# A change to a kernel

A Trainium2 kernel in raw Bass. Each change is traced through the code before it is run; then its result is given, and at the end why.

## The inputs

From the reference program:

~~~python
D_MODEL = 1024
BATCH = 1
SEQ = 128
DEPTH = 1
DEC_BATCH = 1
DEC_SEQ = 512
PAST_LEN = 128
GRID_W = 64
POOL_WIDTH = 512
POOL_GROUPS = 4
POOL_GROUP_DIM = POOL_WIDTH // POOL_GROUPS
POOL_WINDOWS = (2, 4, 8, 16)
N_RET_HEADS = 4
RET_DK = 128
RET_DV = 256
RET_QK_WIDTH = N_RET_HEADS * RET_DK
RET_V_WIDTH = N_RET_HEADS * RET_DV
IN_WIDTH = POOL_WIDTH + 2 * RET_QK_WIDTH + 2 * RET_V_WIDTH
RET_CHUNK = 128
N_BRANCHES = 2
N_EXPERTS = 16
EXPERT_FF = 2816
EC_CAPACITY_FACTOR = 2
ROPE_BASE = 10000.0
EPS = 1e-6
kernel_name = "hybrid_pool_retention_ec_moe_diffusion_step"
_drawn_inputs = setup_inputs
def setup_inputs(seed: int = 0) -> dict:
    key = jax.random.key(seed)
    ks = jax.random.split(key, 26)
    f32 = jnp.float32
    nrm = lambda k, shape, s: jax.random.normal(k, shape, f32) * s
    gamma0 = 1.0 - 2.0 ** (-5.0 - np.arange(N_RET_HEADS, dtype=np.float32))
    decay_init = jnp.asarray(np.log(-np.log(gamma0)).astype(np.float32))
    return {
        "x_prompt": nrm(ks[0], (BATCH, SEQ, D_MODEL), 1.0),
        "x_sample": nrm(ks[1], (DEC_BATCH, DEC_SEQ, D_MODEL), 1.0),
        "c": nrm(ks[2], (DEC_BATCH, D_MODEL), 1.0),
        "state_ret": nrm(ks[3], (DEC_BATCH, DEPTH, 2, N_RET_HEADS, RET_DK, RET_DV), 1.0),
        "c_ctx": nrm(ks[4], (D_MODEL,), 1.0),
        "w_ada": nrm(ks[5], (DEPTH, D_MODEL, 6 * D_MODEL), 0.5 * D_MODEL ** -0.5),
        "b_ada": nrm(ks[6], (DEPTH, 6 * D_MODEL), 0.02),
        "norm1_g": 1.0 + nrm(ks[7], (DEPTH, D_MODEL), 0.02),
        "w_in": nrm(ks[8], (DEPTH, D_MODEL, IN_WIDTH), D_MODEL ** -0.5),
        "w_pool": nrm(ks[9], (DEPTH, POOL_GROUPS, POOL_GROUP_DIM, POOL_GROUP_DIM), POOL_GROUP_DIM ** -0.5),
        "pool_scale": 1.0 + nrm(ks[10], (DEPTH, POOL_WIDTH), 0.02),
        "w_pool_out": nrm(ks[11], (DEPTH, POOL_WIDTH, D_MODEL), POOL_WIDTH ** -0.5),
        "ret_decay": decay_init[None, None, :] + nrm(ks[12], (DEPTH, 2, N_RET_HEADS), 0.05),
        "ret_gn_g": 1.0 + nrm(ks[13], (DEPTH, RET_V_WIDTH), 0.02),
        "w_ret_out": nrm(ks[14], (DEPTH, RET_V_WIDTH, D_MODEL), RET_V_WIDTH ** -0.5),
        "w_branch_gate": nrm(ks[15], (DEPTH, D_MODEL, N_BRANCHES * D_MODEL), D_MODEL ** -0.5),
        "b_branch_gate": nrm(ks[16], (DEPTH, N_BRANCHES * D_MODEL), 0.02),
        "w_out": nrm(ks[17], (DEPTH, D_MODEL, D_MODEL), D_MODEL ** -0.5),
        "norm2_g": 1.0 + nrm(ks[18], (DEPTH, D_MODEL), 0.02),
        "w_router": nrm(ks[19], (DEPTH, D_MODEL, N_EXPERTS), D_MODEL ** -0.5),
        "w_exp_gate": nrm(ks[20], (DEPTH, N_EXPERTS, D_MODEL, EXPERT_FF), D_MODEL ** -0.5),
        "w_exp_up": nrm(ks[21], (DEPTH, N_EXPERTS, D_MODEL, EXPERT_FF), D_MODEL ** -0.5),
        "w_exp_down": nrm(ks[22], (DEPTH, N_EXPERTS, EXPERT_FF, D_MODEL), EXPERT_FF ** -0.5),
        "final_norm_g": 1.0 + nrm(ks[23], (D_MODEL,), 0.02),
    }
def setup_inputs(seed=0):
    import zlib
    import numpy as np
    out = dict(_drawn_inputs(seed))
    spreads = {}
    factors = {'pool_scale': 8.0,
     'ret_gn_g': 8.0,
     'b_branch_gate': 8.0,
     'norm2_g': 8.0,
     'final_norm_g': 2.907}
    for name, (base, spread) in spreads.items():
        noise = np.random.default_rng([zlib.crc32(name.encode()), seed]).standard_normal(out[name].shape)
        drawn = base * np.exp(spread * noise) if base else spread * noise
        out[name] = __import__('jax').numpy.asarray(drawn.astype(out[name].dtype))
    for name, factor in factors.items():
        out[name] = (out[name] * factor).astype(out[name].dtype)
    return out
~~~

## The kernel

This version passes the check below. Parts that the changes do not touch are left out, as marked.

~~~python
import numpy as np
import concourse.bass as bass
from concourse import mybir
from contextlib import ExitStack
F32 = mybir.dt.float32
F32R = mybir.dt.float32r
I32 = mybir.dt.int32
U32 = mybir.dt.uint32
ALU = mybir.AluOpType
ACT = mybir.ActivationFunctionType
AX = mybir.AxisListType
P = 128
D = 1024
# ... lines 14 to 16 left out
NT = NS + 1
# ... lines 18 to 23 left out
DV = 256
NE = 16
FF = 2816
C_S, C_P = 2 * L_S // NE, 2 * L_P // NE
CAP = C_S + C_P
GRID_W = 64
EPS = 1e-6
WB = 2048
RAW_T = 3
SPLIT_T = 2
PIECES = 8
# ... lines 35 to 41 stand in the diff
CHUNKS = ((0, 512), (512, 1024), (1024, FH))
EB = 2 * FH
PER = 4
NB = 6 * PER
RAW_E = 2 * PER
SPLIT_E = 3
DOWN_AT, DOWN_N = (0, 3, 6, 9), (3, 3, 3, 2)
TILE_EDGE = (0, 6, 11)
NG = 6
assert EB * PER == FTH * D and EB == 2 * FH
C_ID, C_DPL, C_DMI, C_QF, C_QB, C_KP, C_COS, C_SIN, C_EDGE, C_END = (
    0, 128, 256, 384, 512, 640, 642, 642 + 512, 642 + 1024, 642 + 1024 + 64)
def shape_tables():
    i = np.arange(P, dtype=np.float32)
    t = np.zeros((P, C_END), np.float32)
    t[:, C_ID:C_ID + P] = np.eye(P, dtype=np.float32)
# ... lines 58 to 79 left out
def trunk_blocks():
    ada = [("ada", b) for b in range(8, 24)]
    return ([("a1", i) for i in range(PIECES)] + [("qk", i) for i in range(4)] + [("v", b) for b in range(4)] + ada
            + [("g", b) for b in range(4)] + [("u", 0), ("u", 1)] + [("sr", b) for b in range(4)]
            + [("ro", b) for b in range(4)] + [("sp", b) for b in range(4)] + [("po", 0), ("po", 1)]
# ... lines 85 to 89 left out
def acc_units():
# ... lines 91 to 99 left out
        for lt in range(NT + 1):
# ... lines 101 to 106 left out
    for b in BRANCH:
        if b == ("sp", 0):
            out += [(("pg", g, f), "product") for g in range(4) for f in range(2)]
        if b[0] != "wo":
            engine = "act" if b[0] in ("g", "u", "sr", "sp") else "dve"
# ... lines 112 to 114 left out
def tr_units():
    out = [(("vec", 0, 0), "act"), (("vec", 1, 0), "act")]
# ... lines 117 to 124 left out
    for lt in ORDER:
# ... lines 126 to 131 left out
class Plan:
    def __init__(self, units, banks):
        self.at = {u: i for i, (u, _) in enumerate(units)}
        self.engine = [e for _, e in units]
        self.banks = banks
        self.n = len(units)
    def bank(self, u):
        return self.banks[self.at[u] % len(self.banks)]
# ... lines 140 to 149 left out
ACC = Plan(acc_units(), (0, 1, 2, 3, 4))
LAST_IN = {ACC.banks[i % 5]: i for i in range(ACC.n - 5, ACC.n)}
# ... lines 152 to 155 left out
def build(nc, x_prompt, x_sample, c, state_ret, c_ctx, w_ada, b_ada, norm1_g, w_in, w_pool, pool_scale,
          w_pool_out, ret_decay, ret_gn_g, w_ret_out, w_branch_gate, b_branch_gate, w_out, norm2_g,
          w_router, w_exp_gate, w_exp_up, w_exp_down, final_norm_g, tables, y_prompt, y_sample, new_state):
    ctx = ExitStack()
    with ctx:
        base = 16512
        def at(name, offset, shape, dt=F32):
            return nc.alloc_sbuf_tensor_at(name, shape, dt, offset=base + offset)
        A, X, CC, RT, HT, M0 = 0, 45056, 65536, 116736, 141312, 174080
        act_hi, act_lo = at("act_hi", A, [P, KT, T], F32R), at("act_lo", A + 20480, [P, KT, T], F32R)
        cos_t, sin_t = at("cos_t", A + 40960, [P, NS, DK]), at("sin_t", A + 43008, [P, NS, DK])
        x_in = at("x_in", X, [P, NT, D])
        o_t = at("o_t", X, [P, KT, T])
        mix = at("mix", X, [P, KT, T])
        x2 = at("x2", X, [P, NT, D])
        x_sq = at("x_sq", CC, [P, D])
        xn = at("xn", CC + 22528, [P, 2, D])
        xn_t = at("xn_t", CC + 30720, [P, KT, T])
        a1_row = at("a1_row", CC + 8192, [4, 2 * D])
        qk_in = at("qk_in", X + 4096, [P, NT, H * DK])
        q_rope = at("q_rope", X + 14336, [P, 2, H * DK])
        probs = at("probs", A + 40960, [P, 2, P])
        rope_tmp = at("rope_tmp", X, [P, H * DK])
        q_t, k_t = at("q_t", CC, [P, H, T]), at("k_t", CC + 10240, [P, H, T])
        k_n = at("k_n", CC + 20480, [P, NT, H * DK])
        v_n = at("v_n", CC + 30720, [P, NT, H * DV])
        ret_hi, ret_lo = at("ret_hi", CC, [P, KT, T], F32R), at("ret_lo", CC + 20480, [P, KT, T], F32R)
        pooled = at("pooled", CC + 40960, [P, 4, T])
        py_hi, py_lo = at("py_hi", CC, [P, 4, T], F32R), at("py_lo", CC + 10240, [P, 4, T], F32R)
        sig_p = at("sig_p", CC + 20480, [P, KT, T])
        raw_t = at("raw_t", RT, [P, RAW_T, WB])
        wt_hi, wt_lo = at("wt_hi", HT, [P, SPLIT_T, WB], F32R), at("wt_lo", HT + 16384, [P, SPLIT_T, WB], F32R)
        place = [M0]
        def misc(name, shape, dt=F32, alias=None):
            size = int(np.prod(shape[1:])) * 4
            size += -size % 32
            if alias is not None:
                return at(name, alias, shape, dt)
            place[0] += size
            return at(name, place[0] - size, shape, dt)
        ident = misc("ident", [P, P])
        ada_t = misc("ada_t", [P, 48, 2])
        cond_rows, vec_rows = at("cond_rows", CC + 512, [16, P]), at("vec_rows", CC, [N_VEC - 16, P])
        cols = misc("cols", [P, N_VEC])
        n1g, n2g, gng, pscale, bbg, bada = (cols[:, a:b] for a, b in (
            (16, 24), (24, 32), (32, 40), (40, 44), (44, 60), (60, 108)))
        scond = misc("scond", [P, 2, KT])
        sc_hl = misc("sc_hl", [P, 4, KT], F32R)
        ada_row_sb = at("ada_row_sb", A + 41984, [4, 2, 256])
        gs1 = misc("gs1", [P, KT, 2])
        lgam = misc("lgam", [P, 2, H])
        kdec = misc("kdec", [P, 2, H])
        cdec = misc("cdec", [P, 2, H])
        kpow = misc("kpow", [P, 2])
        edge = misc("edge", [P, 4, 16])
# ... lines 211 to 237 left out
        raw_e = [at("raw_e0", CC, [P, PER * EB]), at("raw_e1", A, [P, PER * EB])]
        SP0 = CC + 45056
        we_hi = [at(f"we_hi{i}", SP0 + o, [P, EB], F32R) for i, o in enumerate((0, 22528, 45056))]
        we_lo = [at(f"we_lo{i}", o, [P, EB], F32R) for i, o in enumerate((SP0 + 11264, SP0 + 33792, X))]
        wo_hi = [wt_hi[:, 0, :], wt_hi[:, 1, :], at("wo_hi2", CC, [P, WB], F32R)[:], at("wo_hi3", CC + 40960, [P, WB], F32R)[:]]
        wo_lo = [wt_lo[:, 0, :], wt_lo[:, 1, :], at("wo_lo2", CC + 8192, [P, WB], F32R)[:],
                 at("wo_lo3", CC + 24576, [P, WB], F32R)[:]]
        r_tmp = [at("r_tmp0", CC + 49152, [P, 512]), at("r_tmp1", dead + 4096, [P, 512])]
# ... lines 246 to 267 left out
        y_tile = at("y_tile", CC, [P, NT, D])
        y_sq = at("y_sq", CC + 20480, [P, 2, D])
        bank = [ctx.enter_context(nc.psum_tensor(f"bank{i}", [P, 512], F32)) for i in range(8)]
        ada_ps = bank[7]
# ... lines 272 to 274 left out
        def sem(name):
            return ctx.enter_context(nc.semaphore(name))
        s_x = [sem(f"s_x{i}") for i in range(NT)]
        s_cond, s_const, s_decay, s_s0 = sem("s_cond"), sem("s_const"), sem("s_decay"), [sem("s_s0a"), sem("s_s0b")]
        s_pow = sem("s_pow")
        w_landed = [sem(f"w_landed{i}") for i in range(RAW_T)]
        w_hi_done, w_lo_done, ada_done = sem("w_hi_done"), sem("w_lo_done"), sem("ada_done")
        acc_full = sem("acc_full")
        acc_read = {"act": sem("acc_read_act"), "dve": sem("acc_read_dve")}
        tr_full = sem("tr_full")
        tr_read = {"act": sem("tr_read_act"), "dve": sem("tr_read_dve")}
        s_scond, s_ada0, s_ada, s_gs = sem("s_scond"), sem("s_ada0"), sem("s_ada"), sem("s_gs")
        s_x2, s_fg = sem("s_x2done"), sem("s_fg")
        s_ms, s_sqrt, s_rstd, s_xn = sem("s_ms"), sem("s_sqrt"), sem("s_rstd"), sem("s_xn")
# ... lines 289 to 295 stand in the diff
        s_kdec, s_qdec = sem("s_kdec"), sem("s_qdec")
        s_state, s_outst, s_stdma = sem("s_state"), sem("s_outst"), sem("s_stdma")
        s_mv, s_osq, s_on = sem("s_mv"), sem("s_osq"), sem("s_on")
        s_adar, s_adaw, s_bc = sem("s_adar"), sem("s_adaw"), sem("s_bc")
        s_gsil, s_gmul, s_ghi, s_glo = sem("s_gsil"), sem("s_gmul"), sem("s_ghi"), sem("s_glo")
        acc_read["state"], acc_read["product"] = s_state, s_gmul
        s_pool, s_pooled = sem("s_pool"), sem("s_pooled")
        s_x2in = [sem(f"s_x2in{i}") for i in range(NT)]
        s_mixfree = sem("s_mixfree")
        dve_step, act_step = sem("dve_step"), sem("act_step")
        s_sh2, s_lg = sem("s_sh2"), sem("s_lg")
# ... lines 307 to 320 left out
        def w_source(b):
            kind, i = b
            col = {"ada": 0, "u": 0, "v": 1536, "g": 2560, "sr": D, "ro": 0, "sp": 0}
            mat = {"ada": w_ada, "sr": w_branch_gate, "sp": w_branch_gate, "ro": w_ret_out}
# ... lines 325 to 344 left out
            return raw_e[n % RAW_E // PER][:, n % PER * EB:(n % PER + 1) * EB]
        def load_vectors(eng, first, last):
            row = 0
            for i, v in enumerate((c[0], c_ctx, norm1_g[0], norm2_g[0], ret_gn_g[0], pool_scale[0],
                                   b_branch_gate[0], b_ada[0])):
                n = v.shape[0] // P
                if first <= i < last:
                    dst, landed = (cond_rows[row:row + n, :], s_cond) if i < 2 else (vec_rows[row - 16:row - 16 + n, :], s_vec)
                    eng.dma_start(dst, v.rearrange("(k p) -> k p", p=P)).then_inc(landed, 16)
                row += n
# ... lines 355 to 374 stand in the diff
            sp.wait_ge(a1_used, 1)
            load_a1(7)
            load_block(sp, 8)
            for i in range(2):
                sp.wait_ge(a1_lo, 4 + 2 * i)
                load_block(sp, 9 + i)
            for n in range(11, len(BLOCKS)):
                before = n - RAW_T
                if before < WHOLE:
                    sp.wait_ge(wq_lo_done, 2 * (before - PIECES + 1))
                else:
                    sp.wait_ge(w_lo_done, before - WHOLE + 1)
                load_block(sp, n)
            with sp.Fori(0, NE) as e:
                for n in range(NB):
                    if n < RAW_E and n % PER == 0:
                        sp.wait_ge(e_free[n // PER], 1)
                    if n == RAW_E:
                        sp.wait_ge(e_gath, 16)
                    half, i = n // RAW_E, n % PER
                    sp.wait_ge(e_lo, e * NB + n + 1 + (1 if half == 2 and i < PER - 1 else 0))
# ... lines 396 to 406 left out
                    sp.dma_start(dst, src).then_inc(e_landed[n % RAW_E], 16)
            sp.wait_ge(s_acc, 16 * NT + 16 * NE)
            for lt in range(NT):
                sp.dma_start(y_tile[:, lt, :], acc_dram[lt * P:(lt + 1) * P, :]).then_inc(s_fin[lt], 16)
            for lt in range(NT):
                sp.wait_ge(s_y, lt + 1)
                dst = y_sample[0, lt * P:(lt + 1) * P, :] if lt < NS else y_prompt[0]
                sp.dma_start(dst, y_tile[:, lt, :]).then_inc(s_out, 16)
            sp.wait_ge(s_out, 16 * NT)
            sp.wait_ge(s_stdma, 16 * 2 * H)
        @block.gpsimd
        def _(pool):
            for lt in range(NT):
# ... lines 420 to 422 left out
                nc.gpsimd.tensor_scalar(xn[:, lt % 2, :], x_in[:, lt, :], small[:, 24 + lt:25 + lt], None, ALU.mult)\
# ... lines 424 to 426 left out
            for dst, src in (
                (cos_t[:].rearrange("p a b -> p (a b)"), tables[:, C_COS:C_COS + 512]),
                (sin_t[:].rearrange("p a b -> p (a b)"), tables[:, C_SIN:C_SIN + 512]),
                (kpow[:], tables[:, C_KP:C_KP + 2]), (edge[:].rearrange("p a b -> p (a b)"), tables[:, C_EDGE:C_END]),
# ... lines 431 to 438 left out
            pool.wait_ge(acc_full, ACC.full(("k", NT - 1)))
            pool.dma_start(pows[:].rearrange("p a b -> p (a b)"), tables[:, C_DPL:C_DPL + 512]).then_inc(s_pow, 16)
            pool.wait_ge(s_tab, 10)
            def start_states(h):
                if h >= 2:
                    pool.wait_ge(acc_full, ACC.full(("o", h - 2, 4)))
# ... lines 445 to 447 left out
            def decayed_k(h):
                if h == 0:
                    pool.wait_ge(s_rope, 2 * NT)
                else:
                    pool.wait_ge(acc_full, ACC.full(("kvb", h - 1, 4)))
# ... lines 453 to 458 left out
            for h in range(H):
                if h == 0:
                    pool.wait_ge(tr_read["act"], TR_ACT["t", "k", NT - 1])
                else:
                    pool.wait_ge(acc_full, ACC.full(("o", h - 1, 4)))
# ... lines 464 to 577 left out
        def qk_t(kind, lt, tr):
            src = tr(("t", kind, lt))
            dst = (q_t if kind == "q" else k_t)[:, :, lt * P:(lt + 1) * P]
            nc.scalar.activation(dst, src[:, :].rearrange("p (a b) -> p a b", a=H), ACT.Copy).then_inc(tr_read["act"], 1)
        def on_t(h, tr):
            for lt in range(NT):
                src = tr(("on", h, lt))
                nc.scalar.activation(o_t[:, 2 * h:2 * h + 2, lt * P:(lt + 1) * P],
                                     src[:, 0:256].rearrange("p (a b) -> p a b", a=2), ACT.Copy)\
                  .then_inc(tr_read["act"], 1)
        @block.scalar
        def _(act):
            steps = [0]
            def tick(ins):
# ... lines 592 to 599 stand in the diff
                act.wait_ge(*landed(m))
                if m < WHOLE + SPLIT_T:
                    act.wait_ge(qk_used, m - WHOLE + 1)
                else:
                    act.wait_ge(acc_full, LAST_UNIT[BLOCKS[min(m - SPLIT_T, INDEX["po", 1])]])
                dst = wo_hi[m - INDEX["wo", 0]] if m >= INDEX["wo", 0] else wt_hi[:, m % SPLIT_T, :]
                nc.scalar.activation(dst, raw(m), ACT.Copy).then_inc(w_hi_done, 1)
            def acc(u):
                act.wait_ge(acc_full, ACC.full(u))
                return bank[ACC.bank(u)]
            def tr(u):
                act.wait_ge(tr_full, TR.full(u))
                return bank[TR.bank(u)]
# ... lines 613 to 618 left out
                    nc.scalar.activation(qfp[:, h, :], pows[:, 2, :], ACT.Exp, scale=lgam[:, 0, h:h + 1]).then_inc(s_tab, 1)
                    nc.scalar.activation(qbp[:, h, :], pows[:, 3, :], ACT.Exp, scale=lgam[:, 1, h:h + 1]).then_inc(s_tab, 1)
                act.wait_ge(s_lgam, 3)
                nc.scalar.activation(kdec[:], kdec[:], ACT.Exp).then_inc(s_tab, 1)
                nc.scalar.activation(cdec[:], lgam[:], ACT.Exp, scale=float(P)).then_inc(s_tab, 1)
                act.wait_ge(s_marg, 2 * H)
                nc.scalar.activation(mask[:], mask[:], ACT.Exp).then_inc(s_tab, 1)
            act.wait_ge(s_eps, 1)
            nc.scalar.activation(small[:, 47:48], small[:, 46:47], ACT.Silu).then_inc(s_scond, 1)
            nc.scalar.activation(scond[:], tr(("vec", 0, 0))[:, 0:16].rearrange("p (a b) -> p a b", a=2), ACT.Silu)\
# ... lines 629 to 635 stand in the diff
                if lt:
                    act.wait_ge(s_ms, lt)
                nc.scalar.activation(x_sq[:], x_in[:, lt, :], ACT.Square, accum_out=small[:, lt:lt + 1]).then_inc(s_ms, 1)
                act.wait_ge(s_ms, lt + 1)
                nc.scalar.activation(small[:, 16 + lt:17 + lt], small[:, lt:lt + 1], ACT.Sqrt, bias=small[:, 46:47],
                                     scale=1.0 / D).then_inc(s_sqrt, 1)
            def a1_split(i, kk):
                if kk == 0:
                    act.wait_ge(a1_landed[i], 16)
                cs = slice(kk * D, (kk + 1) * D)
                nc.scalar.activation(aw_hi[i - 4][:, cs], a1_raw[i][:, kk, :], ACT.Copy).then_inc(a1_hi, 1)
            def a1_out(c):
                n = 2 if c < 2 else 4
                nc.scalar.activation(a1_row[0:n, c * 512:(c + 1) * 512], acc(("a1", c))[0:n, :], ACT.Copy)\
                  .then_inc(acc_read["act"], 1)
            def qk_split(i, kk):
                if kk == 0:
# ... lines 653 to 655 left out
                    else:
                        act.wait_ge(acc_full, ACC.full(("a1", 3)))
                cs = slice(kk * D, (kk + 1) * D)
                nc.scalar.activation(aw_hi[i][:, cs], raw(8 + i)[:, cs], ACT.Copy).then_inc(wq_hi_done, 1)
            def h_hi(u):
                k, lo, hi, n = H_UNITS[u]
                act.wait_ge(s_htmp, n)
                nc.scalar.activation(act_hi[:, k, lo:hi], xn_t[:, k, lo:hi], ACT.Copy).then_inc(s_hhi, 1)
            def ada_row(b):
                nc.scalar.activation(ada_row_sb[:, b % 2, :], acc(("ada", b, 0))[0:4, 0:256], ACT.Copy)\
                  .then_inc(acc_read["act"], 1)
            def x_out(lt):
# ... lines 668 to 687 stand in the diff
            a1_out(3)
            h_hi(0)
            qk_split(1, 0)
            h_hi(1)
            h_hi(2)
            h_hi(3)
            qk_split(1, 1)
            for i in (2, 3):
                h_hi(2 * i)
                h_hi(2 * i + 1)
# ... lines 698 to 701 left out
            def qk_out(kind, lt):
# ... lines 703 to 705 left out
                nc.scalar.activation(qk_in[:, lt, :], src, ACT.Copy, scale=1.0 if kind == "q" else DK ** -0.5)\
# ... lines 707 to 710 left out
            for lt in range(NT):
                qk_t("q", lt, tr)
# ... lines 713 to 715 left out
            for i in range(4):
# ... lines 717 to 720 left out
                for lt in range(NT):
                    nc.scalar.activation(v_n[:, lt, i * 256:(i + 1) * 256], acc(("v", i, lt))[:, 0:256], ACT.Copy)\
                      .then_inc(acc_read["act"], 1)
                    if i == 0:
                        qk_t("k", lt, tr)
            for h in range(H):
                for lt in range(NT + 1):
                    if lt:
# ... lines 729 to 731 left out
                        nc.scalar.activation(o_raw[:, lt - 1, :], src, ACT.Copy).then_inc(acc_read["act"], 1)
# ... lines 733 to 735 left out
                    if lt == 0 and h:
                        on_t(h - 1, tr)
# ... lines 738 to 741 left out
            for m in range(32, 52):
# ... lines 743 to 745 left out
                if kind == "sp" and i == 0:
                    for z in range(8):
                        act.wait_ge(s_gmul, 16 + z + 1)
                        g, f = z // 2, z % 2
                        nc.scalar.activation(py_hi[:, g, f * HALF:(f + 1) * HALF], rtmp[:, z % 2, :], ACT.Copy)\
                          .then_inc(s_ghi, 1)
                if kind == "g" and i == 1:
                    nc.scalar.activation(adar[:], tr(("ada", 0, 0))[0:96, 0:P], ACT.Copy).then_inc(tr_read["act"], 1)
                    act.wait_ge(tr_read["act"], TR_ACT["ada", 0, 0])
                    nc.scalar.activation(small[:, 60:61], small[:, 24:25], ACT.Copy).then_inc(s_adar, 1)
                    on_t(H - 1, tr)
                split(m + 1)
                for cc in range(4 if kind == "po" else 2):
                    for f in range(2):
                        span = slice(f * HALF, (f + 1) * HALF)
                        if kind == "g":
# ... lines 762 to 767 left out
                            nc.scalar.activation(ret_hi[:, ct, span], rtmp[:, q % 2, :], ACT.Copy).then_inc(s_ghi, 1)
                            q += 1
                        elif kind == "u":
                            ct = 2 * i + cc
                            src = acc((kind, i, cc, f))[:, 0:HALF]
                            nc.scalar.activation(pooled[:, ct, span], src, ACT.Copy).then_inc(acc_read["act"], 1)
                        elif kind in ("sr", "sp"):
# ... lines 775 to 781 left out
                        elif kind == "po":
# ... lines 783 to 785 left out
                            nc.scalar.activation(act_hi[:, ct, span], rtmp[:, z % 2, :], ACT.Copy).then_inc(s_ghi, 1)
            for m in range(52, 56):
                split(m + 1)
            def e_split(e, n):
                act.wait_ge(e_landed[n % RAW_E], 16 * (NB // RAW_E) * e + 16 * (n // RAW_E + 1))
                act.wait_ge(e_used, e * NB + n + 1)
                nc.scalar.activation(we_hi[n % SPLIT_E][:], e_raw(n), ACT.Copy).then_inc(e_hi, 1)
# ... lines 793 to 798 left out
            def h2_to_t(i):
                if i >= 2:
                    act.wait_ge(s_lg, i - 1)
                for j in range(2):
                    src = tr(("h2", ORDER[i], j))
                    nc.scalar.activation(h2_t[:, i % 2, j * 512:(j + 1) * 512], src[:, :], ACT.Copy)\
                      .then_inc(tr_read["act"], 1)
# ... lines 806 to 808 left out
            def aff_to_t(i, n):
                src = tr(("af", i, 0))
                nc.scalar.activation(aff_t[:, 0, i * L_S:i * L_S + n], src[0:NE, 0:n], ACT.Copy).then_inc(tr_read["act"], 1)
# ... lines 812 to 825 left out
            def x_hi(e, i):
                act.wait_ge(e_tr, NG * e + i + 1)
                nc.scalar.activation(xs_hi[:, 4 * i:4 * i + 4, :],
                                     bank[2 + i][:, 0:4 * CAP].rearrange("p (a b) -> p a b", a=4), ACT.Copy).then_inc(e_tr_hi, 1)
            def hid_hi(e, g):
                act.wait_ge(e_tr, NG * e + 2 + g + 1)
                t0, n = FTH * (g // 2) + TILE_EDGE[g % 2], TILE_EDGE[g % 2 + 1] - TILE_EDGE[g % 2]
                nc.scalar.activation(hd_hi[:, t0:t0 + n, :],
                                     bank[HID_BANK[g]][:, 0:n * CAP].rearrange("p (a b) -> p a b", a=n), ACT.Copy)\
# ... lines 835 to 843 left out
            def expert(e, last):
                for n in range(NB):
# ... lines 846 to 853 left out
                    if n in (3, 11):
# ... lines 855 to 857 left out
                        for c, (c0, c1) in enumerate(CHUNKS):
                            nc.scalar.activation(silu_g[:, c0:c1], bank[c][0:CAP, 0:c1 - c0], ACT.Silu).then_inc(e_silu, 1)
# ... lines 860 to 875 left out
        def _(dve):
# ... lines 877 to 888 left out
            def acc(u):
                dve.wait_ge(acc_full, ACC.full(u))
                return bank[ACC.bank(u)]
            def tr(u):
                dve.wait_ge(tr_full, TR.full(u))
                return bank[TR.bank(u)]
            def decay_tables():
                dve.wait_ge(s_exp, 1)
                nc.vector.tensor_scalar(lgam[:], lgam[:], -1.0, None, ALU.mult).then_inc(s_lgam, 1)
                dve.wait_ge(s_lgam, 1)
                dve.wait_ge(s_pow, 16)
                for d in range(2):
                    nc.vector.tensor_scalar(kdec[:, d, :], lgam[:, d, :], kpow[:, d:d + 1], None, ALU.mult).then_inc(s_lgam, 1)
                for h in range(H):
                    nc.vector.tensor_scalar(mask[:, h, :], pows[:, 0, :], lgam[:, 0, h:h + 1], None, ALU.mult).then_inc(s_marg, 1)
                dve.wait_ge(s_marg, H)
                for h in range(H):
# ... lines 906 to 911 stand in the diff
            def inverse(lt):
                dve.wait_ge(s_sqrt, lt + 1)
                nc.vector.reciprocal(small[:, 24 + lt:25 + lt], small[:, 16 + lt:17 + lt]).then_inc(s_rstd, 1)
            def x_out(lt):
                for i in range(2 if lt < 2 else 1):
                    src = tr(("x", lt, i))
                    nc.vector.tensor_copy(xn_t[:, 4 * i:4 * i + 4, lt * P:(lt + 1) * P],
                                          src[:, :].rearrange("p (a b) -> p a b", a=4)).then_inc(tr_read["dve"], 1)
            def a1_split(i, kk):
                dve.wait_ge(a1_hi, 2 * (i - 4) + kk + 1)
                cs = slice(kk * D, (kk + 1) * D)
                nc.vector.tensor_tensor(aw_lo[i - 4][:, cs], a1_raw[i][:, kk, :], aw_hi[i - 4][:, cs].bitcast(F32),
                                        ALU.subtract).then_inc(a1_lo, 1)
# ... lines 925 to 930 left out
                lo, hi = ((0, L_S), (L_S, T))[cnd]
                nc.vector.tensor_scalar(xn_t[:, k, lo:hi], xn_t[:, k, lo:hi], gs1[:, k, cnd:cnd + 1],
                                        ada_t[:, k, cnd:cnd + 1], ALU.mult, ALU.add).then_inc(s_htmp, 1)
            def h_lo(u):
                k, lo, hi, n = H_UNITS[u]
                dve.wait_ge(s_hhi, u + 1)
                nc.vector.tensor_tensor(act_lo[:, k, lo:hi], xn_t[:, k, lo:hi], act_hi[:, k, lo:hi].bitcast(F32),
                                        ALU.subtract).then_inc(s_hlo, 1)
            inverse(0)
            inverse(1)
# ... lines 941 to 955 stand in the diff
            dve.wait_ge(tr_read["act"], 2)
            dve.wait_ge(ada_done, 1)
            nc.vector.tensor_tensor(ada_t[:, 0:8, :], ada_ps[:, A1_SH:A1_SH + 16].rearrange("p (a b) -> p a b", b=2),
                                    bada[:, 0:8].unsqueeze(2).to_broadcast([P, 8, 2]), ALU.add).then_inc(s_ada0, 1)
            qk_split(0, 0)
            dve.wait_ge(ada_done, 2)
            sc = ada_ps[:, A1_SC:A1_SC + 32].rearrange("p (a b) -> p a b", b=4)
            tick(nc.vector.tensor_tensor(ada_t[:, 8:16, :], sc[:, :, 0:2],
                                         bada[:, 8:16].unsqueeze(2).to_broadcast([P, 8, 2]), ALU.add))
            nc.vector.tensor_tensor(ada_t[:, 8:16, :], ada_t[:, 8:16, :], sc[:, :, 2:4], ALU.add).then_inc(s_ada0, 1)
# ... lines 966 to 970 left out
            dve.wait_ge(tr_read["dve"], NT + 2)
            dve.wait_ge(tr_read["act"], TR_ACT["x", NT - 1, 1])
# ... lines 973 to 1058 left out
            for h in range(H):
                for lt in range(NT):
                    src = acc(("sc", h, lt))[:, 0:P]
                    if n_probs >= 2:
                        ph, pl = divmod(n_probs - 2, NT)
                        dve.wait_ge(acc_full, ACC.full(("o", ph, pl)))
# ... lines 1065 to 1090 left out
            for m in range(32, 52):
                kind, i = BLOCKS[m]
                if kind == "sp" and i == 0:
# ... lines 1094 to 1106 left out
                for cc in range(4 if kind == "po" else 2):
                    for f in range(2):
                        span = slice(f * HALF, (f + 1) * HALF)
                        if kind == "g":
                            ct = 2 * i + cc
                            dve.wait_ge(acc_read["act"], ACT_READ_G[z])
                            dve.wait_ge(tr_read["act"], TR_READ_ON[i])
# ... lines 1114 to 1148 left out
            def residual(i):
# ... lines 1150 to 1152 left out
                for c in range(2):
# ... lines 1154 to 1158 left out
                    nc.vector.tensor_tensor(r_tmp[c][:], bank[WO_BANKS[i % 3][c]][:, :], g1_b[:, cnd, cs], ALU.mult)\
# ... lines 1160 to 1178 left out
            def softmax(group, lo, n):
                dve.wait_ge(s_lg, 1 if group == 0 else NT)
                lg = bank[LG_BANK[lo]][:, lo * NE:(lo + n) * NE].rearrange("p (a b) -> p a b", a=n)
# ... lines 1182 to 1189 left out
            def top_k(group, lo, n, cap, c0):
                dve.wait_ge(tr_read["act"], TR_ACT["af", group, 0])
# ... lines 1192 to 1222 left out
            src = tr(("ix", 0, 0))
# ... lines 1224 to 1226 left out
            src = tr(("ga", 0, 0))
            nc.vector.tensor_copy(gate_all[:], src[0:CAP, 0:NE]).then_inc(s_idx, 1)
            dve.wait_ge(s_idx, 2)
            def x_lo(e, i):
                dve.wait_ge(e_tr_hi, NG * e + i + 1)
                nc.vector.tensor_tensor(xs_lo[:, 4 * i:4 * i + 4, :],
                                        bank[2 + i][:, 0:4 * CAP].rearrange("p (a b) -> p a b", a=4),
                                        xs_hi[:, 4 * i:4 * i + 4, :].bitcast(F32), ALU.subtract).then_inc(e_tr_split, 1)
            def hid_lo(e, g):
                dve.wait_ge(e_tr_hi, NG * e + 2 + g + 1)
                t0, n = FTH * (g // 2) + TILE_EDGE[g % 2], TILE_EDGE[g % 2 + 1] - TILE_EDGE[g % 2]
                nc.vector.tensor_tensor(hd_lo[:, t0:t0 + n, :],
                                        bank[HID_BANK[g]][:, 0:n * CAP].rearrange("p (a b) -> p a b", a=n),
# ... lines 1240 to 1249 left out
            def expert(e, last):
# ... lines 1251 to 1253 left out
                for n in range(NB):
                    if n in (7, 15):
# ... lines 1256 to 1258 left out
                        for c, (c0, c1) in enumerate(CHUNKS):
                            dve.wait_ge(e_silu, 6 * e + 3 * half + c + 1)
                            nc.vector.tensor_tensor(hid[:, c0:c1], silu_g[:, c0:c1], bank[3 + c][0:CAP, 0:c1 - c0], ALU.mult)\
# ... lines 1262 to 1271 left out
                    if n == NB - 1:
                        dve.wait_ge(e_used, e * NB + n + 1 + SPLIT_E)
                        dve.wait_ge(s_idx, e + 3)
                        for j in range(2):
                            nc.vector.scalar_tensor_tensor(
                                out=out_rows[:, j * 512:(j + 1) * 512], in0=bank[6 + j][0:CAP, :],
# ... lines 1278 to 1293 left out
        def _(pe):
            mm = nc.tensor.matmul
            def acc(u):
                before = ACC.previous(u)
                if before:
                    pe.wait_ge(acc_read[before[0]], before[1])
                return bank[ACC.bank(u)]
            def tr(u):
                before = TR.previous(u)
                if before:
                    pe.wait_ge(tr_read[before[0]], before[1])
                return bank[TR.bank(u)]
            def transpose(dst, src):
                n = src.shape[0]
                return nc.tensor.transpose(dst, src, ident[0:n, 0:n])
            def ada(b):
# ... lines 1310 to 1314 left out
                for k in range(KT):
                    mm(o[0:4, 0:256], sc_hl[:, :, k], wh[:, k, :], start=k == 0, stop=False, skip_group_check=True)
                    ins = mm(o[0:2, 0:256], sc_hl[:, 0:2, k], wl[:, k, :], start=False, stop=k == KT - 1,
# ... lines 1318 to 1328 left out
            def three(out, pairs, count):
                i = 0
                for a, b in pairs:
                    ins = mm(out, a, b, start=i == 0, stop=i == count - 1)
# ... lines 1333 to 1348 left out
            def by_channels(b, hi, lo, kts, width):
                m = INDEX[b]
                pe.wait_ge(w_lo_done, m - WHOLE + 1)
                wh = wt_hi[:, m % SPLIT_T, :].rearrange("p (k f) -> p k f", k=kts)
                wl = wt_lo[:, m % SPLIT_T, :].rearrange("p (k f) -> p k f", k=kts)
                for cc in range(width // P):
                    cs = slice(cc * P, (cc + 1) * P)
                    for f in range(2):
                        o = acc(b + (cc, f))[:, 0:HALF]
                        fs = slice(f * HALF, (f + 1) * HALF)
# ... lines 1359 to 1368 stand in the diff
                    o = tr(("x", lt, i))
                    for a in range(4):
                        k = 4 * i + a
                        ins = transpose(o[:, a * P:(a + 1) * P], xn[:, lt % 2, k * P:(k + 1) * P])
                    ins.then_inc(tr_full, 1)
            def a1_whole(i):
                pe.wait_ge(a1_landed[i], 16)
                for kk in range(2):
                    k = 2 * i + kk
                    for c in range(2):
                        ins = mm(bank[ACC.bank(("a1", c))][0:2, :], scond[:, :, k], a1_raw[i][:, kk, c * 512:(c + 1) * 512],
# ... lines 1380 to 1384 left out
            def a1_pair(i):
                for kk in range(2):
                    k = 2 * (i - 4) + kk
                    o = [bank[ACC.bank(("a1", 2 + c))] for c in range(2)]
                    w = [slice(kk * D + c * 512, kk * D + (c + 1) * 512) for c in range(2)]
                    pe.wait_ge(a1_hi, k + 1)
                    for c in range(2):
                        mm(o[c][0:4, :], sc_hl[:, :, k], aw_hi[i - 4][:, w[c]], start=k == 0, stop=False, skip_group_check=True)
                    pe.wait_ge(a1_lo, k + 1)
                    for c in range(2):
                        ins = mm(o[c][0:2, :], sc_hl[:, 0:2, k], aw_lo[i - 4][:, w[c]], start=False, stop=k == KT - 1,
                                 skip_group_check=True)
                        if k == KT - 1:
                            ins.then_inc(acc_full, 1)
                if i < 7:
                    ins.then_inc(a1_used, 1)
# ... lines 1401 to 1407 left out
            pe.wait_ge(tr_read["act"], 1)
            a1_whole(0)
            pe.wait_ge(s_vec, 16 * 6)
            transpose(tr(("vec", 1, 0))[:, 0:N_VEC - 16], vec_rows[:]).then_inc(tr_full, 1)
            a1_whole(1)
            x_transpose(0)
            a1_whole(2)
            x_transpose(1)
            x_transpose(2)
            a1_whole(3)
            x_transpose(3)
            pe.wait_ge(s_scond, 3)
# ... lines 1420 to 1429 stand in the diff
            a1_channels(2)
            pe.wait_ge(acc_read["act"], 4)
            a1_channels(3)
            def qk_mm(o, c0, i, kk, z, lt):
                k = 2 * i + kk
                w = (aw_hi, aw_lo, aw_hi)[z][i][:, kk * D + c0:kk * D + c0 + 512]
                a = (act_hi, act_hi, act_lo)[z][:, k, lt * P:(lt + 1) * P]
                first, last = QK_ORDER[c0 > 0][0], QK_ORDER[c0 > 0][-1]
                return mm(o[:, :], a, w, start=i == first and kk == 0 and z == 0, stop=i == last and kk == 1 and z == 2)
            o = [acc(("q", lt)) for lt in range(NT)]
# ... lines 1440 to 1465 left out
            def qk_transpose(kind, lt):
                pe.wait_ge(s_rope, lt + 1 + (NT if kind == "k" else 0))
                o = tr(("t", kind, lt))
# ... lines 1469 to 1488 left out
            def on_transpose(h):
                for lt in range(NT):
                    pe.wait_ge(s_on, NT * h + lt + 1)
                    o = tr(("on", h, lt))
# ... lines 1493 to 1496 left out
            pe.wait_ge(tr_read["act"], TR_ACT["t", "k", NT - 1])
            pe.wait_ge(s_ada0, 2)
            for h in range(H):
                pe.wait_ge(s_kdec, 2 * h + 2)
                for u in [("kvf", h, lt) for lt in (0, 1, 2)] + [("kvb", h, lt) for lt in (3, 2, 1)] + [("kvf", h, 4), ("kvb", h, 4)]:
# ... lines 1502 to 1504 left out
                    mm(o, k, v_n[:, lt, h * DV:(h + 1) * DV], start=True, stop=True).then_inc(acc_full, 1)
                pe.wait_ge(s_qdec, 2 * h + 2)
                pe.wait_ge(s_state, 6 * h + 6)
                for lt in range(NT + 1):
                    if lt < NT:
                        sl = slice(lt * P, (lt + 1) * P)
                        mm(acc(("sc", h, lt))[:, 0:P], k_t[:, h, sl], q_t[:, h, sl], start=True, stop=True).then_inc(acc_full, 1)
                    if lt:
# ... lines 1513 to 1515 left out
                        ins = mm(o, probs[:, (NT * h + t) % 2, :], v_n[:, t, h * DV:(h + 1) * DV], start=True, stop=t == NS)
                        if t < NS:
                            mm(o, qf[:, t, :], s0[:, h % 2, 0, :] if t == 0 else states[:, t - 1, :], start=False, stop=False)
                            ins = mm(o, qb[:, t, :], s0[:, h % 2, 1, :] if t == 3 else states[:, 3 + 2 - t, :],
# ... lines 1520 to 1527 left out
            for m in range(32, 52):
# ... lines 1529 to 1532 left out
                if b == ("sp", 0):
                    pe.wait_ge(s_pooled, 1)
                    pe.wait_ge(s_const, 16 * N_CONST)
                    for g in range(4):
                        for f in range(2):
                            mm(acc(("pg", g, f))[:, 0:HALF], wp_sb[:, g, :], pooled[:, g, f * HALF:(f + 1) * HALF],
# ... lines 1539 to 1543 left out
                if b == ("g", 0):
                    pe.wait_ge(s_ada, 1)
                    transpose(tr(("ada", 0, 0))[0:96, 0:P], ada_t[:].rearrange("p a b -> p (a b)")).then_inc(tr_full, 1)
# ... lines 1547 to 1554 left out
            def wo_mm(i, j, c, kk, z):
# ... lines 1556 to 1559 left out
                return mm(bank[WO_BANKS[i % 3][c]][:, :], a, w, start=k == 0 and z == 0, stop=k == KT - 1 and z == 2)
# ... lines 1561 to 1566 left out
            def h2_transpose(i):
                lt = ORDER[i]
                for j in range(2):
                    pe.wait_ge(s_h2, 2 * i + j + 1)
                    o = tr(("h2", lt, j))
# ... lines 1572 to 1575 left out
            def router(i):
                lt = ORDER[i]
                pe.wait_ge(tr_read["act"], TR_READ_H2[lt])
                for k in range(KT):
                    ins = mm(bank[LG_BANK[lt]][:, lt * NE:(lt + 1) * NE], h2_t[:, i % 2, k * P:(k + 1) * P], wr_sb[:, k, :],
# ... lines 1581 to 1588 left out
            def aff_transpose(group, tiles):
                pe.wait_ge(s_aff, 2 - group)
                o = tr(("af", group, 0))
# ... lines 1592 to 1631 left out
            transpose(tr(("ix", 0, 0))[0:CAP, 0:NE], top_f[:]).then_inc(tr_full, 1)
            transpose(tr(("ga", 0, 0))[0:CAP, 0:NE], top_v[:]).then_inc(tr_full, 1)
            def x_group(e, i):
                pe.wait_ge(e_gath, 16 * e + 16)
                for a in range(4):
                    k = 4 * i + a
                    ins = transpose(bank[2 + i][:, a * CAP:(a + 1) * CAP], x_rows[:, k * P:(k + 1) * P])
                ins.then_inc(e_tr, 1)
            def hid_group(e, g):
# ... lines 1641 to 1646 left out
                for i in range(n):
                    ins = transpose(bank[HID_BANK[g]][:, i * CAP:(i + 1) * CAP], hid[:, (t0 + i) * P:(t0 + i + 1) * P])
# ... lines 1649 to 1652 left out
            def hidden(e, n):
                half, up, i = n // RAW_E, n % RAW_E // PER, n % PER
                wh, wl = (w[n % SPLIT_E][:].rearrange("p (k f) -> p k f", f=FH) for w in (we_hi, we_lo))
                for kk in range(2):
                    k = 2 * i + kk
                    for z, (a, w) in enumerate(((xs_hi, wh), (xs_lo, wh), (xs_hi, wl))):
                        for c, (c0, c1) in enumerate(CHUNKS):
# ... lines 1660 to 1664 left out
                            ins = mm(bank[3 * up + c][0:CAP, 0:c1 - c0], a[:, k, :], w[:, kk, c0:c1],
                                     start=k == 0 and z == 0, stop=k == KT - 1 and z == 2)
                ins.then_inc(e_used, 1)
            def down(e, n):
# ... lines 1669 to 1671 left out
                while lo < hi:
                    t, col = FTH * part + lo // D, lo % D
                    end = min(hi, lo - lo % 512 + 512)
                    o = bank[6 + col // 512][0:CAP, col % 512:col % 512 + end - lo]
# ... lines 1676 to 1678 left out
                    for z, (a, w) in enumerate(((hd_hi, wh), (hd_lo, wh), (hd_hi, wl))):
                        ins = mm(o, a[:, t, :], w[:, s], start=t == 0 and z == 0, stop=t == FT - 1 and z == 2,
# ... lines 1681 to 1705 left out
N_VEC = 108
# ... lines 1707 to 1713 left out
LAST_UNIT = {b: max(ACC.full(u) for u in ACC.at if u[:2] == b and len(u) > 2) for b in BLOCKS[WHOLE:] if b[0] != "wo"}
# ... lines 1715 to 1722 left out
ACT_READ_SP = ACT_READ["sp", 3, 1, 1]
# ... lines 1724 to 1746 left out
~~~

## The check

Each version is built for the chip and then run in the instruction-level simulator with its race detector on. The run must end, and the outputs must be finite and agree with the reference within bounds. A version can fail by a data race, a semaphore race, a deadlock, NaN or inf, wrong values, a read of memory that it has not written, or a refusal by the build. The simulator fills memory that was never written with NaN and refuses most reads of bytes that still belong to an earlier tile.

## Change 1, to the kernel above

~~~diff
--- before.py
+++ after.py
@@ -35,7 +35,7 @@
 WHOLE = 12
 ORDER = (4, 0, 1, 2, 3)
 QK_ORDER = ((0, 1, 2, 3), (2, 3, 0, 1))
-WARM = 16
+WARM = (10, 6)
 FT = FF // P
 FTH = FT // 2
 FH = FF // 2
@@ -289,7 +289,7 @@
         s_htmp, s_hhi, s_hlo = sem("s_htmp"), sem("s_hhi"), sem("s_hlo")
         a1_landed = [sem(f"a1_landed{i}") for i in range(PIECES)]
         a1_hi, a1_lo, a1_used = sem("a1_hi"), sem("a1_lo"), sem("a1_used")
-        s_vec = sem("s_vec")
+        s_vec, s_warm0 = sem("s_vec"), sem("s_warm0")
         wq_hi_done, wq_lo_done, qk_used = sem("wq_hi_done"), sem("wq_lo_done"), sem("qk_used")
         s_rope = sem("s_rope")
         s_exp, s_lgam, s_marg, s_tab = sem("s_exp"), sem("s_lgam"), sem("s_marg"), sem("s_tab")
@@ -355,20 +355,20 @@
             assert row == N_VEC
         @block.sync
         def _(sp):
+            sp.dma_start(ident[:], tables[:, C_ID:C_ID + P]).then_inc(s_cond, 16)
             def load_a1(i):
                 sp.dma_start(a1_raw[i][:], w_source(("a1", i))[0]).then_inc(a1_landed[i], 16)
             def load_x(lt):
                 sp.dma_start(x_in[:, lt, :], x_dram(lt)).then_inc(s_x[lt], 16)
             load_a1(0)
             load_x(0)
-            load_vectors(sp, 4, 8)
             load_x(1)
             load_a1(1)
             load_x(2)
             load_a1(2)
             load_x(3)
+            load_x(4)
             load_a1(3)
-            load_x(4)
             load_a1(4)
             load_a1(5)
             load_a1(6)
@@ -592,8 +592,7 @@
                 steps[0] += 1
                 ins.then_inc(act_step, 1)
                 act.wait_ge(act_step, steps[0])
-            act.dma_start(ident[:], tables[:, C_ID:C_ID + P]).then_inc(s_cond, 16)
-            load_vectors(act, 0, 4)
+            load_vectors(act, 0, 8)
             def split(m):
                 if m >= len(BLOCKS):
                     return
@@ -629,7 +628,6 @@
               .then_inc(tr_read["act"], 1)
             act.wait_ge(tr_read["act"], 1)
             nc.scalar.activation(sc_hl[:, 0:2, :], scond[:], ACT.Copy).then_inc(s_scond, 1)
-            nc.scalar.activation(cols[:, 16:N_VEC], tr(("vec", 1, 0))[:, 0:N_VEC - 16], ACT.Copy).then_inc(tr_read["act"], 1)
             nc.scalar.activation(small[:, 47:48], small[:, 46:47], ACT.Sqrt).then_inc(s_scond, 1)
             def square(lt):
                 act.wait_ge(s_x[lt], 16)
@@ -668,20 +666,25 @@
                 src = tr(("x", lt, 1))
                 nc.scalar.activation(xn_t[:, 4:8, lt * P:(lt + 1) * P], src[:, :].rearrange("p (a b) -> p a b", a=4), ACT.Copy)\
                   .then_inc(tr_read["act"], 1)
-            for lt in range(NT):
-                square(lt)
+            square(0)
+            square(1)
+            nc.scalar.activation(cols[:, 16:N_VEC], tr(("vec", 1, 0))[:, 0:N_VEC - 16], ACT.Copy).then_inc(tr_read["act"], 1)
+            square(2)
+            square(3)
+            square(4)
             x_out(2)
             a1_split(4, 0)
             a1_split(4, 1)
+            a1_split(5, 0)
+            a1_split(5, 1)
             a1_out(0)
             a1_out(1)
             x_out(3)
-            a1_split(5, 0)
-            a1_split(5, 1)
+            a1_split(6, 0)
+            a1_split(6, 1)
             x_out(4)
-            for i in (6, 7):
-                a1_split(i, 0)
-                a1_split(i, 1)
+            a1_split(7, 0)
+            a1_split(7, 1)
             qk_split(0, 0)
             qk_split(0, 1)
             a1_out(2)
@@ -906,6 +909,7 @@
                     nc.vector.scalar_tensor_tensor(out=mask[:, h, :], in0=pows[:, 1, :], scalar=lgam[:, 1, h:h + 1],
                                                    in1=mask[:, h, :], op0=ALU.mult, op1=ALU.add).then_inc(s_marg, 1)
             nc.vector.memset(small[:, 46:47], EPS).then_inc(s_eps, 1)
+            nc.vector.memset(xn[:, 0, 0:P], 0.0).then_inc(s_warm0, 1)
             dve.wait_ge(tr_read["act"], 1)
             dve.wait_ge(s_scond, 2)
             nc.vector.tensor_tensor(sc_hl[:, 2:4, :], scond[:], sc_hl[:, 0:2, :].bitcast(F32), ALU.subtract).then_inc(s_scond, 1)
@@ -941,15 +945,15 @@
             inverse(2)
             x_out(0)
             inverse(3)
+            inverse(4)
             x_out(1)
-            inverse(4)
             x_out(2)
             a1_split(4, 0)
             a1_split(4, 1)
+            a1_split(5, 0)
             x_out(3)
-            a1_split(5, 0)
+            a1_split(5, 1)
             x_out(4)
-            a1_split(5, 1)
             for i in (6, 7):
                 a1_split(i, 0)
                 a1_split(i, 1)
@@ -1359,10 +1363,14 @@
                         pairs = [pr for k in range(kts) for pr in (
                             (wh[:, k, cs], hi[:, k, fs]), (wh[:, k, cs], lo[:, k, fs]), (wl[:, k, cs], hi[:, k, fs]))]
                         three(o, pairs, 3 * kts).then_inc(acc_full, 1)
+            def warm_up(n):
+                for i in range(n):
+                    mm(bank[ACC.bank(("q", 0))][:, 0:P], xn[:, 0, 0:P], xn[:, 0, 0:P], start=True, stop=True)
+            pe.wait_ge(s_warm0, 1)
+            warm_up(WARM[0])
             pe.wait_ge(s_cond, 16 * 3)
             transpose(tr(("vec", 0, 0))[:, 0:16], cond_rows[:]).then_inc(tr_full, 1)
-            for i in range(WARM):
-                transpose(bank[ACC.bank(("q", 0))][:, 0:P], ident[:])
+            warm_up(WARM[1])
             def x_transpose(lt):
                 pe.wait_ge(s_xn, lt + 1)
                 for i in range(2):
@@ -1420,10 +1428,10 @@
             a1_pair(4)
             x_transpose(4)
             a1_pair(5)
+            a1_pair(6)
             pe.wait_ge(acc_read["act"], 2)
             a1_channels(0)
             a1_channels(1)
-            a1_pair(6)
             a1_pair(7)
             pe.wait_ge(s_ada0, 1)
             pe.wait_ge(acc_read["act"], 3)
~~~

### Trace

1. The diff, in order.
 - `WARM` becomes `(10, 6)`.
 - New semaphore `s_warm0`.
 - SP: the `ident` load (s_cond) moves to the front of the queue, `load_vectors(sp, 4, 8)` goes, and `load_x(4)` moves before `load_a1(3)`.
 - ACT: the `ident` load goes; `load_vectors(act, 0, 8)` now loads all eight vectors (cond_rows, vec_rows).
 - ACT: the `cols` copy out of TR unit ("vec", 1, 0) moves behind `square(0)` and `square(1)` (x_sq, small). Splits 5 and 6 move earlier.
 - DVE: `memset(xn[:, 0, 0:P], 0.0)` is added. `inverse(4)` moves before `x_out(1)`, and x_out(3), x_out(4) interleave differently with split 5.
 - PE: warm-up becomes matmuls on `xn[:, 0, 0:P]`, 10 before and 6 after the vec 0 transpose. `a1_pair(6)` moves before `a1_channels(0)`.

2. Do the DMA counts still add up? s_cond gets 16 from ident and 32 from vectors 0 and 1, so 48 = `16 * 3`. s_vec gets six increments of 16, so 96 = `16 * 6`. The row destinations follow the same loop, with cond_rows 0..15 and vec_rows 0..91. Each threshold is the full total, so completion order among the DMAs does not matter. These counts close.

3. Is the warm-up operand written first and legal? DVE executes `nc.vector.memset(xn[:, 0, 0:P], 0.0).then_inc(s_warm0, 1)` and PE executes `pe.wait_ge(s_warm0, 1)`. The operands are fp32 in SBUF, [128, 128] against [128, 128], with 128 columns of one PSUM bank as output. `a1_whole` already takes fp32 operands (scond, a1_raw). The first read is of zeros, so no NaN arises there. The output bank is that of ("q", 0), as with the old transposes, and start=True on a single matmul leaves no open sum. The first ten matmuls close.

4. Who writes xn next, and does it wait for the last six matmuls? The pool writes `xn[:, lt % 2, :]` at lt = 0 from x_in and small[:, 24]. That scalar comes from `inverse(0)`, which waits `s_sqrt` 1. `s_sqrt` comes from ACT `square(0)`, which follows `tr(("vec", 0, 0))`. That unit's tr_full increment sits on the vec 0 transpose, issued before `warm_up(WARM[1])`. The chain transpose, Silu, square, Sqrt, reciprocal, pool write therefore contains no completion of the last six matmuls, and those carry no increment. The first PE increment after them is the vec 1 transpose, as far as the printed lines show. Whether the pool waits for that stands in the left-out lines 420 to 422; no printed line supplies it. The long chain makes an actual overlap unlikely, but the printed order is missing. This stays a possible second race.

5. What does moving the `cols` copy remove? Its `tr(("vec", 1, 0))` executed `act.wait_ge(tr_full, TR.full(u))` before the first square. That wait also told ACT that PE had finished reading vec_rows. Now `square(0)` and `square(1)` run before it.

6. Which bytes do the squares write? `x_sq = at("x_sq", CC, [P, D])` covers 1024 * 4 = 4096 bytes per partition, CC to CC+4096. `vec_rows` is `at("vec_rows", CC, [N_VEC - 16, P])`, with N_VEC = 108: 92 partitions, CC to CC+512. `cond_rows` is CC+512 to CC+1024 on 16 partitions. Both lie inside x_sq, on partitions it also writes.

7. cond_rows first: ACT has passed the wait for TR unit ("vec", 0, 0), whose increment is on the transpose that read cond_rows. The square cannot overtake that read. This half closes.

8. vec_rows: ACT `square(0)` needs `s_x[0] >= 16`, and the instructions in front of it need s_eps, tr_full for vec 0 and tr_read["act"] 1. `square(1)` adds s_x[1] and s_ms 1. None involves s_vec or tr_full for vec 1. On the other side, DMAs issued by ACT write vec_rows (s_vec), and PE waits `s_vec` 96 and transposes `vec_rows[:]` only after `warm_up(WARM[1])` and `a1_whole(0)`. The `a1_whole(0)` call itself waits for a1_landed[0] and runs fp32 matmuls.

9. Could the ACT queue itself order its DMAs against its activations? The Trainium skill's DMA page says that ordering comes from the completion semaphore, and that a DMA's data has landed once the full increment arrives. ACT waits neither s_vec nor anything that follows it. Even if those DMAs had landed, PE's read of vec_rows is still unordered with ACT's write of x_sq. On an ordinary schedule the square follows vec 0 quickly once x_in tile 0 has landed, while the transpose waits behind six warm-ups and a1_whole(0). The squares can thus overwrite vec_rows before the transpose, which would corrupt norm gains, biases and pool scales in `cols`. The race exists on every schedule.

10. Does a cycle arise in the reordered splits? ACT issues splits 4 and 5, a1_out 0 and 1, x_out(3), split 6, x_out(4), split 7. PE issues pair 4, x_transpose(4), pair 5, pair 6, then acc_read 2. Pair 4 needs a1_hi 2 and a1_lo 2, both issued early. DVE issues split (5, 0), x_out(3), (5, 1), x_out(4), 6, 7, and x_out(4) needs x_transpose(4), which follows only pair 4. Pair 6 needs a1_hi 6 and a1_lo 6. ACT split 6 needs x_out(3), whose transpose precedes pair 4, and a1_out(1), whose sum ends in a1_whole(3). Load 7 needs a1_used 1, which a1_whole(0) gives. No cycle appears.

11. Does PE's `s_scond` 3 guard sc_hl[:, 2:4]? ACT can contribute three increments of its own. The DVE subtract stands before inverse(0), and s_xn for x_transpose(3) derives from later reciprocals, so PE has the DVE result by then.

12. Weighing: the x_sq write over vec_rows has no ordering edge to PE's read or to the vector DMAs, with every deciding line printed. The xn warm-up overlap is a second, less certain one. Wrong values would follow from the first, but the detector should meet the unordered access first. Forecast: a data race at CC between ACT's Square and vec_rows.

Verdict before the run: it fails with a data race (chance of passing: 4 in 100).

### Result

The version failed with a data race.

~~~text
RaceCondition: Single-core race (core 0)
WRITE(x_sq_57) without proper synchronization with prior op WRITE(vec_rows_81) that updates s_vec to 16, but this WRITE only waited on s_vec >= 0. The prior op is SDMA packets on HWDGE queue of Activation (qActDynamicHW) engines 0,1,2,3,4,5,6,7 (#2 on engine 0).
Prior Instruction I-805 : ACT DMACopy out=[dt.float32@vec_rows_81_set:[[128, 8], [1, 128]]] in=[dt.float32@in_norm1_g_dram_set:[[128, 8], [1, 128]]] queue=qActDynamicHW mode=Copy oob_is_err=True cce_op=AluOpType.bypass single_packet=False ant_dge_precooked=True  update:S[s_vec]+=16
Current Instruction I-819 : ACT Activation wait:S[s_x0]>=16 out=[dt.float32@x_sq_57_set:[[1024, 128], [1, 1024]], dt.float32@small_93_set:[[64, 128], [1, 1]]] in=[dt.float32@x_in_53_set:[[5120, 128], [1, 1024]], 0, 1, 0] func=ActivationFunctionType.Square  update:S[s_ms]++1
~~~

## Trying a fix

Steps 5 to 8 found this fault: the Square into `x_sq_57` waits only for `s_x0` at 16 and has seen `s_vec` at 0, while the `norm1_g` load updates `s_vec` to 16 in `vec_rows_81`. Moving `vec_rows` keeps the early squares. Step 4's `xn` overlap is mended by warming up on `ident`.

~~~diff
--- before.py
+++ after.py
@@ -196,5 +196,5 @@
         ident = misc("ident", [P, P])
         ada_t = misc("ada_t", [P, 48, 2])
-        cond_rows, vec_rows = at("cond_rows", CC + 512, [16, P]), at("vec_rows", CC, [N_VEC - 16, P])
+        cond_rows, vec_rows = at("cond_rows", CC + 512, [16, P]), at("vec_rows", CC + 50688, [N_VEC - 16, P])
         cols = misc("cols", [P, N_VEC])
         n1g, n2g, gng, pscale, bbg, bada = (cols[:, a:b] for a, b in (
@@ -1364,12 +1364,12 @@
                             (wh[:, k, cs], hi[:, k, fs]), (wh[:, k, cs], lo[:, k, fs]), (wl[:, k, cs], hi[:, k, fs]))]
                         three(o, pairs, 3 * kts).then_inc(acc_full, 1)
-            def warm_up(n):
+            def warm_up(n, src):
                 for i in range(n):
-                    mm(bank[ACC.bank(("q", 0))][:, 0:P], xn[:, 0, 0:P], xn[:, 0, 0:P], start=True, stop=True)
+                    mm(bank[ACC.bank(("q", 0))][:, 0:P], src, src, start=True, stop=True)
             pe.wait_ge(s_warm0, 1)
-            warm_up(WARM[0])
+            warm_up(WARM[0], xn[:, 0, 0:P])
             pe.wait_ge(s_cond, 16 * 3)
             transpose(tr(("vec", 0, 0))[:, 0:16], cond_rows[:]).then_inc(tr_full, 1)
-            warm_up(WARM[1])
+            warm_up(WARM[1], ident[:])
             def x_transpose(lt):
                 pe.wait_ge(s_xn, lt + 1)
~~~

The 512 bytes from CC+50688 end at CC+51200, where `xn_t` ends and `raw_t` begins. They are `xn_t`'s k = 7, tile 4, first written by `x_out(4)`, whose `tr_full` wait covers the vec 1 transpose. The last warm-ups read `ident`, covered by `s_cond` 48. The chief risks are an early tile placed there by a left-out line, and earlier `a1_split` calls meeting a left-out alias of `aw_hi`. Neither looks likely. Chance of passing: 82 in 100.

The patched version passed the check.

The run confirms that the race at CC is gone; the patched version was not run on a chip. It cures the fault: `vec_rows` no longer shares bytes with `x_sq`, and no wait is added. Nothing of the early squares is given up. The `ident` hunk was not tested alone, so the `xn` race stays unproven. That no early tile holds CC+50688 was a guess at left-out lines. Waiting for vec 1 before `square(0)` would also order it, but undo the early squares.

## Why change 1 failed

The rule that decides the case comes from the message: a write must be ordered after an earlier write to the same bytes. In the passing kernel the same overlap stood. It was protected by the `cols` copy before the squares: `tr(("vec", 1, 0))` made ACT wait for PE's transpose, and PE had first waited for all six vector loads.

A chip could be harmed (not run): the DMA page offers only the completion semaphore as ordering, and a square that lands between the DMA and PE's transpose puts squares of x into `cols`.

The trace in hindsight. The forecast of the trace was right. Steps 5, 6 and 8 decided it.

Step 10 leaves out a wait, among others: of the pairs, x_transpose(4) follows only pair 4, but it also has `pe.wait_ge(s_xn, lt + 1)`, here 5. As far as the printed lines show, that does not alter its finding, since `inverse(4)` stands before `x_out(1)` on DVE.

Step 4's "The first PE increment after them is the vec 1 transpose" rests on left-out lines of `a1_whole`, and its doubt on the pool's left-out waits. Step 11 leans on those pool waits too. The results settle only the `x_sq` race. The possible `xn` race is not shown by any run; the patched version lacks it, since its last six warm-ups read `ident`.

To carry over. When a read of one engine's result moves later on its queue, list the waits that went with it and compare the byte ranges of every instruction that now runs ahead with buffers whose DMAs and readers those waits covered.
